# A change to a kernel

A Trainium2 kernel in Tile. Each change is traced through the code before it is run; then its result is given, and at the end why.

## The inputs

From the reference program:

~~~python
D_MODEL = 1024
BATCH = 1
SEQ = 2048
DEPTH = 1
N_MIXERS = 3
HEAD_DIM = 64
N_HEADS = D_MODEL // HEAD_DIM
REL_BUCKETS = 32
REL_MAX_DIST = 2048
Q_BLOCK = 128
LN_EPS = 1e-5
GLA_HEADS = 4
GLA_DK = D_MODEL // 2 // GLA_HEADS
GLA_DV = D_MODEL // GLA_HEADS
GLA_GATE_RANK = 16
GLA_TAU = 16.0
GLA_CHUNK = 64
GLA_IN = 2 * GLA_HEADS * GLA_DK + 2 * GLA_HEADS * GLA_DV + GLA_GATE_RANK
NSA_KV_GROUPS = 4
NSA_Q_PER_KV = N_HEADS // NSA_KV_GROUPS
CMP_LEN = 32
CMP_STRIDE = 16
CMP_HIDDEN = 256
SEL_LEN = 64
SEL_TOP = 16
WIN_LEN = 512
NSA_IN = N_HEADS * HEAD_DIM + 6 * NSA_KV_GROUPS * HEAD_DIM + 3 * N_HEADS
DIL_GROUPS = ((128, 1), (512, 4), (2048, 16))
DIL_IN = len(DIL_GROUPS) * 3 * N_HEADS * HEAD_DIM
D_FF = 2816
CONV_W = 3
DN_ALPHA = (2 * DEPTH) ** 0.25
DN_BETA = (8 * DEPTH) ** -0.25
kernel_name = "hybrid_gla_nsa_dilated_deepnorm"
_drawn_inputs = setup_inputs
def setup_inputs(seed: int = 0) -> dict:
    key = jax.random.key(seed)
    keys = iter(jax.random.split(key, 32))
    def nrm(shape, std):
        return std * jax.random.normal(next(keys), shape, jnp.float32)
    n_a, n_b, n_c = (len(range(m, DEPTH, N_MIXERS)) for m in range(N_MIXERS))
    D = D_MODEL
    hd = N_HEADS * HEAD_DIM
    return {
        'x': nrm((BATCH, SEQ, D), 1.0),
        'c': nrm((BATCH, D), 1.0),
        'rel_table': nrm((REL_BUCKETS, N_HEADS), 0.5),
        'mod_w': nrm((DEPTH, 2, D, 3 * D), 0.5 * D ** -0.5),
        'mod_b': nrm((DEPTH, 2, 3 * D), 0.02),
        'ln_g': 1.0 + nrm((DEPTH, 2, D), 0.02),
        'ln_b': nrm((DEPTH, 2, D), 0.02),
        'gla_w_in': nrm((n_a, D, GLA_IN), D ** -0.5),
        'gla_w_a2': nrm((n_a, GLA_GATE_RANK, GLA_HEADS * GLA_DK), GLA_GATE_RANK ** -0.5),
        'gla_b_a': nrm((n_a, GLA_HEADS * GLA_DK), 0.1),
        'gla_norm_g': 1.0 + nrm((n_a, GLA_DV), 0.02),
        'gla_w_o': nrm((n_a, GLA_HEADS * GLA_DV, D), DN_BETA * (GLA_HEADS * GLA_DV) ** -0.5),
        'nsa_w_in': nrm((n_b, D, NSA_IN), D ** -0.5),
        'nsa_cmp_pe': nrm((n_b, 2, CMP_LEN, HEAD_DIM), 0.1),
        'nsa_cmp_w1': nrm((n_b, 2, CMP_LEN * HEAD_DIM, CMP_HIDDEN), (CMP_LEN * HEAD_DIM) ** -0.5),
        'nsa_cmp_b1': nrm((n_b, 2, CMP_HIDDEN), 0.02),
        'nsa_cmp_w2': nrm((n_b, 2, CMP_HIDDEN, HEAD_DIM), CMP_HIDDEN ** -0.5),
        'nsa_w_o': nrm((n_b, hd, D), DN_BETA * hd ** -0.5),
        'dil_w_in': nrm((n_c, D, DIL_IN), D ** -0.5),
        'dil_w_o': nrm((n_c, hd, D), DN_BETA * hd ** -0.5),
        'ffn_w_up': nrm((DEPTH, D, 2 * D_FF), D ** -0.5),
        'ffn_conv_w': nrm((DEPTH, CONV_W, D_FF), CONV_W ** -0.5),
        'ffn_conv_b': nrm((DEPTH, D_FF), 0.02),
        'ffn_w_down': nrm((DEPTH, D_FF, D), DN_BETA * D_FF ** -0.5),
    }
def setup_inputs(seed=0):
    import zlib
    import numpy as np
    out = dict(_drawn_inputs(seed))
    spreads = {}
    factors = {'gla_b_a': 3.161, 'gla_norm_g': 21.464, 'ffn_conv_b': 8.0}
    for name, (base, spread) in spreads.items():
        noise = np.random.default_rng([zlib.crc32(name.encode()), seed]).standard_normal(out[name].shape)
        drawn = base * np.exp(spread * noise) if base else spread * noise
        out[name] = __import__('jax').numpy.asarray(drawn.astype(out[name].dtype))
    for name, factor in factors.items():
        out[name] = (out[name] * factor).astype(out[name].dtype)
    return out
~~~

## The kernel

This version passes the check below. Parts that the changes do not touch are left out, as marked.

~~~python
from contextlib import ExitStack
import concourse.bass as bass
import concourse.tile as tile
from concourse import mybir
from concourse.masks import make_identity
from concourse._compat import with_exitstack
F32 = mybir.dt.float32
F32R = mybir.dt.float32r
U32 = mybir.dt.uint32
AF = mybir.ActivationFunctionType
ALU = mybir.AluOpType
PSUM = bass.MemoryType.PSUM
DRAM = bass.MemoryType.DRAM
P = 128
D = 1024
S = 2048
KT = D // P
NH = 4
DV = 256
TB = 512
NTB = S // TB
CH = 64
DFF = 2816
NJ = DFF // P
HALF = 1024
NP = NJ // 2
AHEAD = 2
SPIN = (20, 6, 9)
KEEP = [2] * 10 + [1] * 4 + [0] * 10 + [1] * 8
ALPHA = 2.0 ** 0.25
EPS = 1e-5
QSCALE = 128 ** -0.5
@with_exitstack
def kernel_body(
    ctx: ExitStack,
    tc: tile.TileContext,
    x: bass.AP,
    xT: bass.AP,
    cT: bass.AP,
    mws: bass.AP,
    mwg: bass.AP,
    mbs: bass.AP,
    mbg: bass.AP,
    lncol: bass.AP,
    lnrow: bass.AP,
    wab: bass.AP,
    wa: bass.AP,
    wa2: bass.AP,
    ba: bass.AP,
    ng: bass.AP,
    wup: bass.AP,
    cw: bass.AP,
    cb: bass.AP,
    wdn: bass.AP,
    out: bass.AP,
):
    nc = tc.nc
    load = nc.sync.dma_start
    store = nc.sync.dma_start
    const = ctx.enter_context(tc.tile_pool(name="const", bufs=1))
    smp = ctx.enter_context(tc.tile_pool(name="smp", bufs=6))
    rawp = ctx.enter_context(tc.tile_pool(name="rawp", bufs=4))
    hlp = ctx.enter_context(tc.tile_pool(name="hlp", bufs=4))
    t2p = ctx.enter_context(tc.tile_pool(name="t2p", bufs=5))
    zp = ctx.enter_context(tc.tile_pool(name="zp", bufs=4))
    ps = ctx.enter_context(tc.tile_pool(name="ps", bufs=1, space=PSUM))
    dram = ctx.enter_context(tc.tile_pool(name="dram", bufs=1, space=DRAM))
    def order(later, earlier):
        tc.add_manual_dep(later.ins, earlier.ins.name,
                          mybir.DependencyInfo(mybir.DependencyClass.NoSync, mybir.DependencyReason.DATA),
                          reason="issue order")
    def load_later(dst, src):
        order(load(dst, src), stream_loads[-1])
    def psum(tag, bufs=1):
        return ps.tile([P, 512], F32, tag=tag, name="ps_" + tag, bufs=bufs)
    def raw_tile(name="raw"):
        return rawp.tile([P, 1024], F32, tag="raw", name=name)
    def z_tile(name="z"):
        return zp.tile([P, 1024], F32, tag="z", name=name)
    turn = [0]
    def hl_tile(tag=None):
        if tag is None:
            tag = ("h0", "h1", "h2", "h2")[turn[0] % 4]
            turn[0] += 1
        return hlp.tile([P, 2, 1024], F32R, tag=tag, name="hl", bufs=2 if tag == "h2" else 1)
    def act_tile(name):
        return actp.tile([P, 2, 512], F32R, tag="act", name=name)
    def split(h, l, src, lsrc=None):
        if "last" in accs:
            order(nc.scalar.copy(h, src), accs["last"])
        else:
            nc.scalar.copy(h, src)
        return nc.vector.tensor_tensor(l, src if lsrc is None else lsrc, h.bitcast(F32), op=ALU.subtract)
    def mm3(po, a, b, first, last, resumed=False):
        nc.tensor.matmul(po, a[0], b[0], start=first, stop=False, skip_group_check=resumed)
        nc.tensor.matmul(po, a[0], b[1], start=False, stop=False, skip_group_check=resumed)
        return nc.tensor.matmul(po, a[1], b[0], start=False, stop=last, skip_group_check=resumed)
    stream = []
    issued = []
    stream_loads = []
    taken = [0]
    ahead = [0]
    loaded = []
    accs = {}
    def load_unit():
        raw = raw_tile()
        stream_loads.append(load(raw, stream[len(stream_loads)][0]))
        loaded.append(raw)
    def issue(n):
        while len(issued) < min(n, len(stream)):
            src, fold, keep_in, kept = stream[len(issued)]
            if kept is not None:
                hl = hl_tile()
                stream_loads.append(load(hl.bitcast(F32), kept))
                issued.append(hl)
                continue
            if not loaded:
                load_unit()
            raw = loaded.pop(0)
            if fold is not None:
                fold(raw)
            hl = hl_tile()
            split(hl[:, 0], hl[:, 1], raw)
            if keep_in is not None:
                store(keep_in, hl.bitcast(F32))
            issued.append(hl)
    def unit():
        n = taken[0]
        taken[0] += 1
        issue(n + 1 + ahead[0])
        return issued[n]
    c_sb = const.tile([P, KT], F32, name="c_sb")
    load(c_sb, cT)
    mbs_sb = const.tile([P, 2, KT, 2], F32, name="mbs_sb")
    load(mbs_sb, mbs)
    cs = const.tile([P, KT], F32, name="cs")
    nc.scalar.activation(cs, c_sb, AF.Silu)
    nc.vector.tensor_scalar(mbs_sb[:, :, :, 1], mbs_sb[:, :, :, 1], 1.0, None, op0=ALU.add)
    ones = const.tile([P, P], F32, name="ones")
    nc.vector.memset(ones, 1.0)
    one = ones[:, 0:1]
    still = const.tile([P, 256], F32R, name="still")
    nc.vector.memset(still.bitcast(F32), 1.0)
    mhalf = const.tile([P, 4], F32, name="mhalf")
    nc.vector.memset(mhalf, -0.5)
    def rsqrt_eps(o, i):
        nc.gpsimd.tensor_scalar(o, i, EPS, None, op0=ALU.add)
        nc.gpsimd.tensor_tensor(o, o, mhalf[:, 0:o.shape[1]], op=ALU.pow)
    ident = const.tile([P, P], F32, name="ident")
    make_identity(nc, ident)
    maskf = const.tile([P, P], F32, name="maskf")
    nc.gpsimd.memset(maskf, 1.0)
    nc.gpsimd.affine_select(out=maskf, in_=maskf, pattern=[[1, P]], compare_op=ALU.is_ge, fill=0.0,
                            base=0, channel_multiplier=-1)
    mask = maskf.bitcast(U32)
    md = const.tile([P, 2, KT, 2], F32, name="md")
    lnc = const.tile([P, 2, KT], F32, name="lnc")
    ba_sb = const.tile([P, NH], F32, name="ba_sb")
    ng_sb = const.tile([P, 2], F32, name="ng_sb")
    cw_sb = const.tile([P, NJ, 3], F32, name="cw_sb")
    cb_sb = const.tile([P, NJ], F32, name="cb_sb")
    halo = const.tile([P, NJ, 2], F32, name="halo")
    A2 = const.tile([P, KT], F32, name="A2")
    B2 = const.tile([P, KT], F32, name="B2")
    zn_d = [dram.tile([P, D], F32, name=f"zn_d{i}") for i in range(S // P)]
    hc_d = [[dram.tile([P, NP, 512], F32, name=f"hc_d{h}_{i}") for i in range(7)] for h in range(2)]
    wc_d = [dram.tile([P, NP, 512], F32, name=f"wc_d{i}") for i in range(7)]
    wh_d = [dram.tile([P, 2, 1024], F32, name=f"wh_d{j}") for j in range(NJ)]
    ws_d = [dram.tile([P, 2, 512], F32, name=f"ws_d{j}") for j in range(NJ)]
    xt_d = [[[dram.tile([P, 1024], F32, name=f"xt_d{h}_{i}_{r}") for r in range(2)] for i in range(7)] for h in range(2)]
    wq_d = [dram.tile([P, 2, 1024], F32, name=f"wq_d{n}") for n in range(32)]
    xm2_d = [[dram.tile([P, 2, TB], F32, name=f"xm2_d{t}_{k}") for k in range(4)] for t in range(NTB)]
    G2_d = dram.tile([P, D], F32, name="G2_d")
    def mod_cols(s, pr, qs, raws=None, after=None, rows=range(KT)):
        if raws is None:
            raws = {}
            for q in qs:
                raws[q] = raw_tile("mraw")
                load(raws[q], mws[s, pr, q])
        for dk in rows:
            if dk // 2 not in qs:
                continue
            wk = raws[dk // 2][:, dk % 2 * 512:dk % 2 * 512 + 512]
            sc = cs[:, dk:dk + 1]
            if dk == 0:
                accs[s, pr] = t2p.tile([P, 512], F32, tag="t2", name="macc")
                i = nc.vector.tensor_scalar(accs[s, pr], wk, sc, None, op0=ALU.mult)
                if after is not None:
                    order(i, after)
            else:
                acc = accs[s, pr]
                accs["last"] = nc.vector.scalar_tensor_tensor(acc, wk, sc, acc, op0=ALU.mult, op1=ALU.add)
    def mod_rows_pe(pr, raws, rows, pm):
        for c in range(4):
            for dk in rows:
                wk = raws[dk // 2][:, dk % 2 * 512 + c * P:dk % 2 * 512 + c * P + P]
                mm = nc.tensor.matmul(pm[:, 4 + c:5 + c], wk, cs[:, dk:dk + 1], start=dk == rows[0], stop=dk == rows[-1])
        return mm
    def mod_fin(s, pr, pm=None):
        acc = accs.pop((s, pr))
        o = md[:, s, 2 * pr:2 * pr + 2]
        b = mbs_sb[:, s, 2 * pr:2 * pr + 2]
        if pm is None:
            pm = psum("w", 4)
        else:
            nc.vector.tensor_tensor(o, pm[:, 4:8].rearrange("p (k c) -> p k c", k=2), b, op=ALU.add)
            b = o
        for c in range(4):
            mm = nc.tensor.matmul(pm[:, c:c + 1], acc[:, c * P:c * P + P], one, start=True, stop=True)
        nc.vector.tensor_tensor(o, pm[:, 0:4].rearrange("p (k c) -> p k c", k=2), b, op=ALU.add)
        return mm
    def gate_step(s, dk, gs):
        if dk == 0:
            gs["acc"] = actp.tile([P, D], F32, tag="act", name="gacc")
        acc = gs["acc"]
        raw = raw_tile("graw")
        load(raw, mwg[s, dk])
        if dk == 0:
            nc.vector.tensor_scalar(acc, raw, cs[:, 0:1], None, op0=ALU.mult)
        else:
            nc.vector.scalar_tensor_tensor(acc, raw, cs[:, dk:dk + 1], acc, op0=ALU.mult, op1=ALU.add)
    def gate_end(s, G, gs):
        load(G, mbg[s:s + 1].partition_broadcast(P))
        for hf in range(2):
            pm = psum("w", 4)
            sl = slice(hf * 512, hf * 512 + 512)
            nc.tensor.matmul(pm, ones, gs["acc"][:, sl], start=True, stop=True)
            nc.vector.scalar_tensor_tensor(G[:, sl], pm, 1.0, G[:, sl], op0=ALU.add, op1=ALU.add)
    X_AT = ((0, 0), (1, 0), (1, 1), (0, 1))
    def x_raw(hf, n, pr, r):
        half, b = X_AT[n]
        load(r, xm2_d[2 * hf + b][2 * half + pr].rearrange("p k t -> p (k t)"))
    def x_pre(hf, pr):
        b11, b21, b22, b12 = [z_tile("xp") for _ in range(4)]
        for n, r in ((0, b11), (3, b12), (2, b22), (1, b21)):
            x_raw(hf, n, pr, r)
        sub = lambda o, a, b: nc.vector.tensor_tensor(o, a, b, op=ALU.subtract)
        sub(b11, b12, b11)
        store(xt_d[hf][4][pr], b11)
        sub(b12, b22, b12)
        store(xt_d[hf][6][pr], b12)
        sub(b22, b22, b11)
        store(xt_d[hf][5][pr], b22)
        sub(b21, b21, b22)
        store(xt_d[hf][3][pr], b21)
    PROD = (0, 1, 5, 6, 4, 3, 2)
    def u_tile(up, name="U"):
        return up.tile([P, 1032], F32, tag="U", name=name, bufs=2)
    def x_stage(up, hf, i):
        raws = []
        for pr in range(2):
            if hf == 0 and i in PROD[:4]:
                r = u_tile(up, "xs")[:, 0:1024]
            else:
                r = z_tile("xs")
            if i < 3:
                x_raw(hf, i, pr, r)
# ... lines 258 to 261 left out
    def x_tile(pool, i):
        tag = "xa" if i in PROD[:4] else "xb"
        return pool.tile([P, 2, 1024], F32R, tag=tag, name="xc", bufs=8 if tag == "xa" else 6)
    def x_fill(pool, X, i, raws, tiles=()):
        X[i] = []
        for pr in range(2):
            t = tiles[pr] if tiles else x_tile(pool, i)
            split(t[:, 0], t[:, 1], raws[pr])
            for k in range(2):
                X[i].append((t[:, 0, k * 512:k * 512 + 512], t[:, 1, k * 512:k * 512 + 512]))
    steps = {}
    pos = [0]
    def at_unit(u, fn, *a):
        steps.setdefault(u, []).append((fn, a))
    def tick():
        u = pos[0]
        pos[0] += 1
        for fn, a in steps.pop(u, []):
            fn(*a)
    pad = ctx.enter_context(tc.tile_pool(name="pad", bufs=1, side="right"))
    pad.tile([P, 56], F32, name="pad")
    gp = ctx.enter_context(tc.tile_pool(name="gp", bufs=1, side="right"))
    if True:
        abx, actx = ExitStack(), ExitStack()
        ab = abx.enter_context(tc.tile_pool(name="ab", bufs=1, reuse_waits="tile"))
        actp = actx.enter_context(tc.tile_pool(name="actp", bufs=16, side="right", reuse_waits="tile"))
        xrow = x.rearrange("(t p) d -> t p d", p=P)
        def make_xm(tb):
            xm = []
            for pr in range(4):
                raw = raw_tile("xraw")
                load(raw, xT[tb, pr])
                for k in range(2):
                    kt = 2 * pr + k
                    r = raw[:, k * 512:k * 512 + 512]
                    nc.vector.tensor_scalar(r, r, md[:, 0, kt, 1:2], md[:, 0, kt, 0:1], op0=ALU.mult, op1=ALU.add)
                    t = act_tile("xm")
                    split(t[:, 0], t[:, 1], r)
                    xm.append(t)
            return xm
        G1 = gp.tile([P, D], F32, tag="G", name="G1")
        def fold_G1(half):
            def f(raw):
                rv = raw.rearrange("p (k c) -> p k c", k=2)
                g = G1[:, None, half * 512:half * 512 + 512].to_broadcast([P, 2, 512])
                nc.gpsimd.tensor_tensor(rv, rv, g, op=ALU.mult)
            return f
        start = {}
        def start_loads(pr):
            w = [actp.tile([P, 1024], F32, tag="act", name="mraw") for q in range(4)]
            for q in range(4):
                load(w[q], mws[0, pr, q])
            xr = z_tile("xraw")
            load(xr, xT[0, pr])
            start[pr] = w, xr
        for n in (4, 5, 0, 1, 2, 3, *range(6, 32)):
            stream.append((wab[n], None if n < 24 else fold_G1((n - 24) // 4), wq_d[n] if KEEP[n] == 0 else None, None))
        start_loads(0)
        war = t2p.tile([P, KT, 16], F32, tag="t2", name="war")
        load(war, wa)
        for n in range(3):
            load_unit()
        start_loads(1)
        def spin(n, pm, after=None):
            for _ in range(n):
                mm = nc.tensor.matmul(pm[:, 256:512], still[:, 0:P], still, start=True, stop=True)
                if after is not None:
                    order(mm, after)
                after = mm
            return after
        pm0 = psum("w", 4)
        spin(SPIN[0], pm0)
        mod_cols(0, 0, range(4), start[0][0], rows=range(5))
        acc_last = accs["last"]
        spin(SPIN[1], pm0, mod_rows_pe(0, start[0][0], (5, 6, 7), pm0))
        load(ba_sb, ba)
        load(ng_sb, ng)
        waw = ab.tile([P, KT, 96], F32R, name="waw")
        for r in range(3):
            order(nc.scalar.copy(waw[:, :, r * 32:r * 32 + 16], war), acc_last)
            nc.vector.tensor_tensor(waw[:, :, r * 32 + 16:r * 32 + 32], war,
                                    waw[:, :, r * 32:r * 32 + 16].bitcast(F32), op=ALU.subtract)
        w2s = ab.tile([96, 512], F32R, name="w2s")
        def make_w2s():
            w2r = t2p.tile([96, 512], F32, tag="t2", name="w2r")
            load(w2r, wa2)
            order(nc.scalar.copy(w2s, w2r), accs["last"])
            nc.vector.tensor_tensor(w2s[64:96], w2r[64:96], w2s[64:96].bitcast(F32), op=ALU.subtract)
        smask = ab.tile([P, TB], F32, name="smask")
        nc.vector.memset(smask, 1.0)
        nc.vector.memset(smask.rearrange("p (c t) -> p c t", t=CH)[:, :, 0:1], 0.0)
        attm = [ab.tile([P, 2, P], F32, name=f"attm{i}") for i in range(2)]
        for t in attm:
            nc.vector.memset(t, 0.0)
        S32 = ab.tile([P, NH, DV], F32, name="S32")
        Shl = [None] * NH
        def mod2():
            nc.vector.tensor_tensor(A2, lnc[:, 0], md[:, 1, :, 1], op=ALU.mult)
            nc.vector.tensor_tensor(B2, lnc[:, 1], md[:, 1, :, 1], op=ALU.mult)
            nc.vector.tensor_tensor(B2, B2, md[:, 1, :, 0], op=ALU.add)
        for tb in range(1, NTB):
            for n in range(32):
                fold = None if n < 24 else fold_G1((n - 24) // 4)
                if KEEP[n] < tb:
                    stream.append((wab[n], None, None, wq_d[n]))
                else:
                    stream.append((wab[n], fold, wq_d[n] if KEEP[n] == tb else None, None))
        silu_done = []
        exp_done = []
        def decays(A3):
            ld = nc.scalar.preload_act_table_set("natural_log_exp_and_others")
            if silu_done:
                order(ld, silu_done[-1])
            res = []
            for h in range(NH):
                lg = psum("w", 4)
                nc.tensor.matmul(lg, w2s[:, h * P:h * P + P], A3, start=True, stop=True)
                bah = ba_sb[:, h:h + 1]
                az = t2p.tile([P, TB], F32, tag="t2", name="az")
                i0 = nc.scalar.activation(az, lg, AF.Abs, bias=bah)
                if h == 0:
                    order(ld, i0)
                mn = t2p.tile([P, TB], F32, tag="t2", name="mn")
                nc.vector.tensor_scalar(mn, lg, bah, 0.0, op0=ALU.add, op1=ALU.min)
                order(nc.scalar.activation(az, az, AF.Exp, scale=-1.0), ld)
                nc.scalar.activation(az, az, AF.Ln, bias=1.0)
                nc.vector.tensor_tensor(mn, mn, az, op=ALU.subtract)
                nc.vector.tensor_tensor_scan(az, smask, mn, 0.0, op0=ALU.mult, op1=ALU.add)
                E1 = ab.tile([P, TB], F32, tag="E", name="E1", bufs=8)
                E2 = ab.tile([P, TB], F32, tag="E", name="E2", bufs=8)
                nc.scalar.activation(E1, az, AF.Exp, scale=1.0 / 16.0)
                exp_done.append(nc.scalar.activation(E2, az, AF.Exp, scale=-1.0 / 16.0))
                el = smp.tile([P, 3, 4], F32, tag="el", name="el", bufs=6)
                ev = E1.rearrange("p (s c t) -> p s c t", s=4, c=2)
                nc.gpsimd.tensor_copy(el[:, 0], ev[:, :, 0, CH - 1])
                nc.gpsimd.tensor_copy(el[:, 2], ev[:, :, 1, CH - 1])
                nc.gpsimd.tensor_tensor(el[:, 1], el[:, 0], el[:, 2], op=ALU.mult)
                res.append((E1, E2, el))
            return res
        def mm_a(pa, xm, kts):
            for kt in kts:
                nc.tensor.matmul(pa[0:96], waw[:, kt], xm[kt][:, 0], start=kt == 0, stop=False)
                nc.tensor.matmul(pa[0:96], waw[:, kt], xm[kt][:, 1], start=False, stop=kt == KT - 1)
        def evac_a(pa):
            A3 = t2p.tile([96, TB], F32R, tag="t2", name="A3")
            nc.scalar.copy(A3, pa[0:96])
            nc.vector.tensor_tensor(A3[32:64], pa[32:64], A3[32:64].bitcast(F32), op=ALU.subtract)
            return A3
        def gemm_a(xm):
            pa = psum("w", 4)
            mm_a(pa, xm, range(KT))
            return evac_a(pa)
        def gemm_start():
            banks = [psum("mm", 4) for _ in range(4)]
            pq, pk, pa = psum("w", 4), psum("w", 4), psum("w", 4)
            fw = []
            xm = []
            def acc(pr, after):
                mod_cols(0, pr, range(4), start[pr][0], after)
            def make(pr):
                mm = mod_fin(0, pr, pm0 if pr == 0 else None)
                if pr == 0:
                    spin(SPIN[2], pm0, mm)
                for kt in (2 * pr, 2 * pr + 1):
                    r = start[pr][1][:, kt % 2 * 512:kt % 2 * 512 + 512]
                    nc.scalar.activation(r, r, AF.Identity, bias=md[:, 0, kt, 0:1], scale=md[:, 0, kt, 1:2])
                    t = act_tile("xm")
                    done = split(t[:, 0], t[:, 1], r)
                    xm.append(t)
                return done
            fw.append(unit())
            done = make(0)
            accs["last"] = done
            fw.append(unit())
            issue(3)
            for pr in range(4):
                if pr < 3:
                    load_unit()
                    if pr < 2:
                        start_loads(pr + 2)
                    acc(pr + 1, done)
                for po, w in ((pq, fw[0]), (pk, fw[1])):
                    wv = w.rearrange("p s (k c) -> p s k c", k=KT)
                    for kt in (2 * pr, 2 * pr + 1):
                        mm3(po, (wv[:, 0, kt], wv[:, 1, kt]), (xm[kt][:, 0], xm[kt][:, 1]), kt == 0, kt == KT - 1)
                if pr < 3:
                    done = make(pr + 1)
                mm_a(pa, xm, (2 * pr, 2 * pr + 1))
                if pr == 2:
                    make_w2s()
                if pr < 3:
                    issue(4 + pr)
                v_part(banks, pr, xm)
            accs.clear()
            ahead[0] = AHEAD
            issue(6 + AHEAD)
            v = evac_v(banks)
            for _ in range(4):
                tick()
            return xm, evac_a(pa), v, pq, pk
        def v_part(banks, u, xm):
            w = unit()
            wv = w.rearrange("p s (k c) -> p s k c", k=2)
            for t in range(4):
                tk = slice(t * P, t * P + P)
                for k in range(2):
                    kt = 2 * u + k
                    mm3(banks[t], (xm[kt][:, 0, tk], xm[kt][:, 1, tk]), (wv[:, 0, k], wv[:, 1, k]),
                        kt == 0, kt == KT - 1)
        def evac_v(banks):
            v = []
            for t in range(4):
                vt = act_tile("v")
                split(vt[:, 0], vt[:, 1], banks[t])
                v.append(vt)
            return v
        def gemm_v(xm, tick):
            banks = [psum("mm", 4) for _ in range(4)]
            for u in range(4):
                v_part(banks, u, xm)
                if u < 3:
                    tick()
            v = evac_v(banks)
            tick()
            return v
        def gemm_f(xm):
            w = unit()
            wv = w.rearrange("p s (k c) -> p s k c", k=KT)
            po = psum("mm", 4)
            for kt in range(KT):
                mm3(po, (wv[:, 0, kt], wv[:, 1, kt]), (xm[kt][:, 0], xm[kt][:, 1]), kt == 0, kt == KT - 1)
            return po
        def gemm_q(xm, E, tick, pq=None):
            E1, E2, el = E
            pq = gemm_f(xm) if pq is None else pq
            Q32 = ab.tile([P, 4, 192], F32, tag="Q32", name="Q32")
            qv = pq.rearrange("p (s c t) -> p s c t", s=4, c=2)
            ev = E1.rearrange("p (s c t) -> p s c t", s=4, c=2)
# ... lines 500 to 503 left out
            Q = ab.tile([P, 2, 4, 192], F32R, tag="Q", name="Q", bufs=2)
            split(Q[:, 0], Q[:, 1], Q32)
            tick()
            return Q
        def gemm_k(xm, E, tick, pk=None):
            E1, E2, el = E
            pk = gemm_f(xm) if pk is None else pk
            KI32 = t2p.tile([P, TB], F32, tag="t2", name="KI32")
            nc.vector.tensor_tensor(KI32, pk, E2, op=ALU.mult)
            KI = zp.tile([P, 2, 512], F32R, tag="z", name="KI")
            split(KI[:, 0], KI[:, 1], KI32)
            kk = KI32.rearrange("p (s c t) -> p s c t", s=4, c=2)
            for c in range(2):
# ... lines 517 to 520 left out
        def gemm_r(xm, tick):
            pr = gemm_f(xm)
            t = ab.tile([P, TB], F32, tag="sr", name="sr", bufs=4)
            a = nc.scalar.activation(t, pr, AF.Silu)
            order(a, exp_done[-1])
            silu_done.append(a)
            tick()
            return t
        def head_a(H):
# ... lines 530 to 532 left out
            KTt = zp.tile([P, 2, 512], F32R, tag="z", name="KTt")
            split(KTt[:, 0], KTt[:, 1], pt)
            H["KT"] = KTt
            KI, Q = H["KI"], H["Q"]
            H["at"] = []
            for g in range(2):
# ... lines 539 to 548 left out
                at = ab.tile([P, 2, 2, P], F32R, tag="at", name="at", bufs=2)
                split(at[:, 0], at[:, 1], am)
                H["at"].append(at)
        def head_b(H):
# ... lines 553 to 555 left out
            for g in range(2):
                pst = psum("w", 4)
                for i in range(2):
                    s = 2 * g + i
                    H["S"].append(Shl[h])
                    if H["last"] and s == 3:
                        continue
                    tk = slice(s * P, s * P + P)
                    po = pst[:, i * DV:i * DV + DV]
                    mm3(po, (KTt[:, 0, tk], KTt[:, 1, tk]), (v[s][:, 0, vs], v[s][:, 1, vs]), True, True)
                for i in range(2):
                    s = 2 * g + i
                    if H["last"] and s == 3:
                        continue
                    po = pst[:, i * DV:i * DV + DV]
# ... lines 571 to 575 left out
                    st1 = ab.tile([P, 2, DV], F32R, tag="Shl", name="Shl", bufs=8)
                    split(st1[:, 0], st1[:, 1], S32[:, h])
                    Shl[h] = st1
                    if i == 0:
                        H["S"][-1] = st1
        def head_c(H):
            h, v, Q = H["h"], H["v"], H["Q"]
            vs = slice((h % 2) * DV, (h % 2) * DV + DV)
            on = zp.tile([P, 4, DV], F32, tag="z", name="on")
            ss = smp.tile([P, 4], F32, tag="ss", name="ss")
            for g in range(2):
# ... lines 587 to 595 left out
                sq = t2p.tile([P, DV], F32, tag="t2", name="sq")
                for i in range(2):
                    s = 2 * g + i
                    nc.scalar.activation(sq, po[:, i * DV:i * DV + DV], AF.Square, scale=1.0 / 16.0,
                                         accum_out=ss[:, s:s + 1])
                gs = slice(2 * g, 2 * g + 2)
                rsqrt_eps(ss[:, gs], ss[:, gs])
                for i in range(2):
                    s = 2 * g + i
                    nc.scalar.activation(on[:, s], po[:, i * DV:i * DV + DV], AF.Copy, scale=ss[:, s:s + 1])
            H["on"] = on
        def head_d(H):
            on = H["on"]
            for e in range(2):
                pt = psum("w", 4)
                for s in range(4):
                    nc.tensor.transpose(pt[:, s * P:s * P + P], on[:, s, e * P:e * P + P], ident)
                sr = H["sr"][e]
                nc.vector.scalar_tensor_tensor(sr, pt, ng_sb[:, e:e + 1], sr, op0=ALU.mult, op1=ALU.mult)
                gt = act_tile("gated")
                split(gt[:, 0], gt[:, 1], sr)
                H["gated"].append(gt)
        def load_z(tb):
            zs = []
            for t in range(4):
                z = z_tile()
                load(z, xrow[tb * 4 + t])
                zs.append(z)
            return zs
        def out_proj(tb, half, gated, zs, tick):
            cs_ = slice(half * 512, half * 512 + 512)
            banks = [psum("mm", 4) for _ in range(4)]
            for u in range(4):
                w = unit()
                wv = w.rearrange("p s (k c) -> p s k c", k=2)
                for t in range(4):
                    tk = slice(t * P, t * P + P)
                    for k in range(2):
                        kt = 2 * u + k
                        mm3(banks[t], (gated[kt][:, 0, tk], gated[kt][:, 1, tk]), (wv[:, 0, k], wv[:, 1, k]),
                            kt == 0, kt == KT - 1)
                if u < 3:
                    tick()
# ... lines 639 to 645 left out
        def ln1_out(tb, zs, kts, after=None):
            for kt in kts:
                pt = psum("w", 4)
                for t in range(4):
                    tr = nc.tensor.transpose(pt[:, t * P:t * P + P], zs[t][:, kt * P:kt * P + P], ident)
                    if after is not None:
                        order(tr, after)
                xt = t2p.tile([P, TB], F32, tag="t2", name="xt")
                if after is not None:
                    nc.scalar.activation(xt, pt, AF.Identity, bias=B2[:, kt:kt + 1], scale=A2[:, kt:kt + 1])
                else:
                    nc.vector.tensor_scalar(xt, pt, A2[:, kt:kt + 1], B2[:, kt:kt + 1], op0=ALU.mult, op1=ALU.add)
                store(xm2_d[tb][kt // 2][:, kt % 2], xt)
        def normalise(z):
            st = smp.tile([P, 2, 6], F32, tag="bst", name="bst")
            for i in range(2):
                nc.vector.bn_stats(st[:, i], z[:, i * 512:i * 512 + 512])
            mv = smp.tile([P, 2], F32, tag="mv", name="mv")
            nc.vector.bn_aggr(mv, st)
            rs = smp.tile([P, 2], F32, tag="rs", name="rs")
            rsqrt_eps(rs[:, 0:1], mv[:, 1:2])
            nc.gpsimd.tensor_scalar(rs[:, 1:2], mv[:, 0:1], rs[:, 0:1], -1.0, op0=ALU.mult, op1=ALU.mult)
            nc.scalar.activation(z, z, AF.Identity, bias=rs[:, 1:2], scale=rs[:, 0:1])
        nxt = {}
        def next_xm(tb):
            nxt["xm"] = make_xm(tb)
        def next_a():
            nxt["A3"] = gemm_a(nxt["xm"])
        def next_decays():
            nxt["E"] = decays(nxt["A3"])
        gs1, gs2 = {}, {}
        def gate2():
            G2t = actp.tile([P, D], F32, tag="act", name="G2t")
            gate_end(1, G2t, gs2)
            store(G2_d, G2t)
            load(cw_sb, cw)
            load(cb_sb, cb)
        for tb in range(NTB):
            last = tb + 1 == NTB
            b = 32 * tb
            gated = []
            Hs = [dict(h=h, last=last, gated=gated) for h in range(NH)]
            for i, u in ((0, 6), (1, 8), (2, 18), (3, 20)):
                at_unit(b + u, head_a, Hs[i])
# ... lines 690 to 708 left out
            if tb == 2:
                at_unit(b + 4, x_pre, 0, 0)
                at_unit(b + 13, x_pre, 0, 1)
            if not last:
                at_unit(b + 25, next_xm, tb + 1)
                at_unit(b + 28, next_a)
# ... lines 715 to 721 left out
            E = nxt["E"]
            for pr in range(2):
                v = v0 if pr == 0 else gemm_v(xm, tick)
                for h in (2 * pr, 2 * pr + 1):
                    H = Hs[h]
# ... lines 727 to 733 left out
            zs = load_z(tb)
            if not last:
                at_unit(b + 32 + 2, ln1_out, tb, zs, range(0, 4))
                at_unit(b + 32 + 3, ln1_out, tb, zs, range(4, 8))
            out_proj(tb, 0, gated, zs, tick)
            if last:
                abx.close()
                up = ctx.enter_context(tc.tile_pool(name="up", bufs=1, reuse_waits="tile"))
# ... lines 742 to 745 left out
            out_proj(tb, 1, gated, zs, tick)
            if last:
                zs_last = zs
            else:
                xm = nxt["xm"]
        actx.close()
    def mmk(po, w, x, first):
        n = len(w)
        for k in range(n):
            mm = mm3(po, w[k], x[k], first and k == 0, k == n - 1, not first)
        return mm
    def add(eng, o, a, b, op=ALU.add):
        return eng.tensor_tensor(o, a, b, op=op)
    SUB = ALU.subtract
    ur = ctx.enter_context(tc.tile_pool(name="ur", bufs=1, side="right", reuse_waits="tile"))
    if True:
        lo, hi = slice(0, 512), slice(512, 1024)
        def w_load(hf, j):
            wu, wg = raw_tile("wu"), raw_tile("wg")
            load(wu, wup[2 * j])
            load(wg, wup[2 * j + 1])
            return dict(hf=hf, j=j, wu=wu, wg=wg)
        def w_sums1(W):
            if W["hf"] == 0:
                W["s3"] = t2p.tile([P, 512], F32, tag="t2", name="s3")
                add(nc.vector, W["s3"], W["wu"][:, lo], W["wg"][:, lo], SUB)
            add(nc.vector, W["wg"][:, lo], W["wg"][:, lo], W["wg"][:, hi])
        def w_h0(W):
            W["h0"] = hl_tile("h0")
            split(W["h0"][:, 0], W["h0"][:, 1], W["wu"])
        def w_sums2(W):
            if W["hf"] == 0:
                add(nc.vector, W["wu"][:, lo], W["wg"][:, lo], W["wu"][:, lo], SUB)
                add(nc.vector, W["wu"][:, hi], W["wu"][:, hi], W["wu"][:, lo], SUB)
        def w_h2(W):
            W["h2"] = hl_tile("h2")
            if W["hf"] == 0:
                split(W["h2"][:, 0], W["h2"][:, 1], W["wu"])
                store(wh_d[W["j"]], W["h2"].bitcast(F32))
            else:
                load(W["h2"].bitcast(F32), wh_d[W["j"]])
        def w_h3(W):
            W["h3"] = ur.tile([P, 2, 512], F32R, tag="h3", name="h3")
            if W["hf"] == 0:
                split(W["h3"][:, 0], W["h3"][:, 1], W["s3"])
                store(ws_d[W["j"]], W["h3"].bitcast(F32))
            else:
                load(W["h3"].bitcast(F32), ws_d[W["j"]])
        def w_h1(W):
            W["h1"] = hl_tile("h1")
            split(W["h1"][:, 0], W["h1"][:, 1], W["wg"])
        WHERE = (("h0", 0), ("h0", 1), ("h2", 1), ("h1", 1), ("h1", 0), ("h2", 0), ("h3", 0))
        def prod(st, i, po, first):
            h, half = WHERE[i]
            t = st["W"][h]
            w = [(t[:, 0, half * 512 + k * P:half * 512 + k * P + P],
                  t[:, 1, half * 512 + k * P:half * 512 + k * P + P]) for k in range(4)]
            mm = mmk(po, w, st["X"][i], first)
            if st["refill"] is not None:
                x_fill(up if i in PROD[:4] else ur, st["refill"], i, ahead_x.pop(0))
                if len(nextx) > 0:
                    ahead_x.append(x_stage(up, 1, nextx.pop(0)))
            return mm
        def keep(po, name):
            t = t2p.tile([P, 512], F32, tag="t2", name=name)
            return t, nc.scalar.copy(t, po)
        def hid_tile(name):
            return ur.tile([P, 512], F32, tag="hid", name=name, bufs=6)
        def conv_a(U, b, j):
            ct = hid_tile("ct")
            o = 512 * b
            nc.scalar.activation(ct, U[:, o + 2:o + 514], AF.Identity, bias=cb_sb[:, j:j + 1], scale=cw_sb[:, j, 2:3])
            return ct
        def conv_b(ct, U, b, j):
            o = 512 * b
            for i in (1, 0):
                nc.vector.scalar_tensor_tensor(ct, U[:, o + i:o + i + 512], cw_sb[:, j, i:i + 1], ct,
                                               op0=ALU.mult, op1=ALU.add)
        def silu(ct, after):
            a = nc.scalar.activation(ct, ct, AF.Silu)
            if after is not None:
                order(a, after)
        held = []
        def hid_out(hf, j, h0, h1):
            m = j // 2
            o = hc_d[hf]
            if j % 2 == 0:
                store(o[0][:, m], h0)
                held.append((h0, h1))
                return
            a11, a21 = held.pop()
            a12, a22 = h0, h1
            store(o[1][:, m], a12)
            store(o[3][:, m], a22)
# ... lines 840 to 845 left out
        def hid_late():
            if late:
                o, m, a11, a12, a22 = late.pop()
                add(nc.vector, a22, a22, a11, SUB)
                store(o[5][:, m], a22)
                add(nc.vector, a12, a12, a22, SUB)
                store(o[2][:, m], a12)
        wd = []
        def down_fold(m):
            for n in range(2):
                r = z_tile("wd")
                load(r, wdn[2 * m + n])
                wd.append(r)
            for r in wd:
                add(nc.vector, r, r, G2, ALU.mult)
        def down_sums(m):
# ... lines 862 to 866 left out
            t3 = t2p.tile([P, 512], F32, tag="t2", name="wt3")
# ... lines 868 to 875 left out
        def prev_gate(p):
            prod(p, 3, p["pa"], False)
            add(nc.vector, p["h0"], p["h0"], p["pa"], ALU.mult)
        def prev_up(p):
            prod(p, 2, p["pc"], False)
            add(nc.vector, p["U"][:, 514:1026], p["pc"], p["u2"])
            if p["hf"] == 0:
                nc.gpsimd.tensor_copy(halo[:, p["j"]], p["U"][:, 1024:1026])
            p["h1"] = conv_a(p["U"], 1, p["j"])
        def prev_end(p, after):
            silu(p["h1"], after)
            add(nc.vector, p["h1"], p["h1"], p["g1"], ALU.mult)
            hid_out(p["hf"], p["j"], p["h0"], p["h1"])
        W = w_load(0, 0)
        w_sums1(W)
# ... lines 891 to 895 left out
        for pr in range(2):
            t = x_tile(ur, 4)
            for k in range(2):
                r = hid_tile("xs")
                load(r, xt_d[0][4][pr][:, k * 512:k * 512 + 512])
                h = t[:, :, k * 512:k * 512 + 512]
                split(h[:, 0], h[:, 1], r)
                X0[4].append((h[:, 0], h[:, 1]))
        def start_rest(last_mm):
            ln1_out(NTB - 1, zs_last, range(8), last_mm)
            for i in (3, 2):
                x_fill(ur, X0, i, x_stage(up, 0, i))
        nextx, ahead_x = list(PROD), []
        todo = {6: [(x_pre, 1, 0)], 9: [(x_pre, 1, 1)]}
        G2 = gp.tile([P, D], F32, tag="G", name="G2")
        load(G2, G2_d)
        prev = None
        for n in range(2 * NJ):
# ... lines 914 to 931 left out
            U = st["U"] = u_tile(up)
# ... lines 933 to 938 left out
            add(nc.vector, U[:, 2:514], pb, p1)
            st["h0"] = conv_a(U, 0, j)
            if Wn is not None:
                w_h0(Wn)
            conv_b(st["h0"], U, 0, j)
            prod(st, 5, pa, False)
            st["u2"], u2i = keep(pa, "u2")
            silu(st["h0"], u2i)
            if Wn is not None:
                w_sums2(Wn)
# ... lines 949 to 952 left out
            if prev is not None:
                conv_b(prev["h1"], prev["U"], 1, prev["j"])
            prod(st, 6, pa, False)
            u3, u3i = keep(pa, "u3")
# ... lines 957 to 971 left out
        prev_up(prev)
        conv_b(prev["h1"], prev["U"], 1, prev["j"])
        prev_end(prev, None)
        hid_late()
    outr = out.rearrange("(t p) d -> t p d", p=P)
    ORDER = (0, 1, 4, 5, 6, 3, 2)
    def row(i):
        if i < 2:
            r = gp.tile([P, D], F32, tag="G", name="row0") if i == 0 else ur.tile([P, D], F32, tag="h3", name="row1")
            load(r, lnrow[i:i + 1].partition_broadcast(P))
            nc.vector.tensor_scalar(r, r, ALPHA, None, op0=ALU.mult)
            return r
        hs = []
        for half in range(2):
            hs.append(ur.tile([P, 512], F32, tag="hid", name=f"row{i}", bufs=6))
            load(hs[-1], lnrow[i:i + 1, half * 512:half * 512 + 512].partition_broadcast(P))
        return hs
# ... lines 989 to 991 left out
    def d_load():
        p, i, g = groups[len(dloaded)]
        n = min(2, NP - g)
        got = []
        for d in (hc_d[p][i], wc_d[i]):
            flip[0] += 1
            r = raw_tile() if flip[0] % 2 else z_tile("draw")
            load(r[:, 0:n * 512], d[:, g:g + n].rearrange("p a c -> p (a c)"))
            got.append(r)
        dloaded.append((n, got))
    def d_split():
        n, raws = dloaded[len(dready)]
        got = []
        for k, r in enumerate(raws):
            if len(dready) % 3 == 2 and len(dready) > 2:
                use = hl_tile()
            else:
                use = up.tile([P, 2, 1024], F32R, tag="xa", name="dhl", bufs=8)
            split(use[:, 0, 0:n * 512], use[:, 1, 0:n * 512], r[:, 0:n * 512])
            got.append(use)
        dready.append(got)
    def d_get(q):
        while len(dloaded) < min(q + 4, len(groups)):
            d_load()
        while len(dready) < min(q + 3, len(groups)):
            d_split()
        return dready[q]
    acc, acct = {}, {}
    def init_acc(p, b, t):
        if t % 2 == 0:
            acct[p, b, t // 2] = ur.tile([P, 2, D], F32, tag="xb", name="acc", bufs=6)
        a = acct[p, b, t // 2][:, t % 2]
        load(a, zn_d[p * 8 + b * 4 + t])
        nc.vector.tensor_tensor(a, a, rows[0], op=ALU.mult)
        nc.vector.tensor_tensor(a, a, rows[1], op=ALU.add)
        acc[p, b, t] = a, smp.tile([P, 4], F32, tag="lsm", name="lsm", bufs=15)
    def ln2(p, b, t):
        a, sm = acc.pop((p, b, t))
        nc.gpsimd.tensor_tensor(sm[:, 2:3], sm[:, 0:1], sm[:, 1:2], op=ALU.add)
        nc.gpsimd.tensor_scalar(sm[:, 2:3], sm[:, 2:3], -1.0 / D, None, op0=ALU.mult)
        sq = u_tile(up, "sq")
        nc.scalar.activation(sq[:, 0:1024], a, AF.Square, bias=sm[:, 2:3], accum_out=sm[:, 3:4])
        ys = []
        for half in range(2):
            cs_ = slice(half * 512, half * 512 + 512)
            y = t2p.tile([P, 512], F32, tag="t2", name="y")
# ... lines 1038 to 1047 left out
    INTO = {0: ("A", 0, 0, False), 1: ("C", 0, 0, True), 4: ("C", 1, 1, False), 5: ("A", 0, 1, False),
# ... lines 1049 to 1053 left out
    for p in range(2):
        bank = {"A": [None] * 4, "C": [None] * 4}
        for i in ORDER:
# ... lines 1057 to 1061 left out
            def mms(t, gi, got):
                n = min(2, NP - 2 * gi)
                h, w = got
                for k in range(n):
                    o = k * 512
                    mm3(bank[kind][t], (h[:, 0, o + t * P:o + t * P + P], h[:, 1, o + t * P:o + t * P + P]),
                        (w[:, 0, o:o + 512], w[:, 1, o:o + 512]),
                        fresh and gi == 0 and k == 0, gi == ng - 1 and k == n - 1, not fresh)
            def evict(t):
                a, sm = acc[p, b, t]
                acc_out = {"accum_out": sm[:, half:half + 1]} if whole else {}
                nc.vector.scalar_tensor_tensor(a[:, cs_], bank[kind][t], 1.0, a[:, cs_],
                                               op0=ALU.mult, op1=ALU.add, **acc_out)
                if outer:
                    ln2(p, b, t)
                elif i in (3, 2):
                    work.append((ln2, p, b, t))
# ... lines 1079 to 1113 left out
    for pr in range(2):
# ... lines 1115 to 1138 left out
def kernel(**inputs):
# ... lines 1140 to 1146 left out
    for name, a in _layout(inputs).items():
        a = _np.ascontiguousarray(a)
        arrays[f"in_{name}_dram"] = a
        args.append(nc.dram_tensor(f"in_{name}_dram", a.shape, _mybir.dt.from_np(a.dtype), kind="ExternalInput").ap())
    args.append(nc.dram_tensor("out_0_dram", (S, D), _mybir.dt.float32, kind="ExternalOutput").ap())
# ... lines 1152 to 1156 left out
~~~

## The check

Each version is built for the chip and then run in the instruction-level simulator with its race detector on. The run must end, and the outputs must be finite and agree with the reference within bounds. A version can fail by a data race, a semaphore race, a deadlock, NaN or inf, wrong values, a read of memory that it has not written, or a refusal by the build. The simulator fills memory that was never written with NaN and refuses most reads of bytes that still belong to an earlier tile. Tile gives a tile its slot at its first write; tiles of one tag take their slots in the order in which the code first writes them, while other ready work may be reordered; a deadlock over slots is found when the kernel is built.

## Change 1, to the kernel above

~~~diff
--- before.py
+++ after.py
@@ -25,7 +25,7 @@
 HALF = 1024
 NP = NJ // 2
 AHEAD = 2
-SPIN = (20, 6, 9)
+SPIN = (22, 3, 9)
 KEEP = [2] * 10 + [1] * 4 + [0] * 10 + [1] * 8
 ALPHA = 2.0 ** 0.25
 EPS = 1e-5
@@ -120,7 +120,7 @@
             if fold is not None:
                 fold(raw)
             hl = hl_tile()
-            split(hl[:, 0], hl[:, 1], raw)
+            accs["hl"] = split(hl[:, 0], hl[:, 1], raw)
             if keep_in is not None:
                 store(keep_in, hl.bitcast(F32))
             issued.append(hl)
@@ -203,7 +203,8 @@
         if pm is None:
             pm = psum("w", 4)
         else:
-            nc.vector.tensor_tensor(o, pm[:, 4:8].rearrange("p (k c) -> p k c", k=2), b, op=ALU.add)
+            i = nc.vector.tensor_tensor(o, pm[:, 4:8].rearrange("p (k c) -> p k c", k=2), b, op=ALU.add)
+            order(i, accs["last"])
             b = o
         for c in range(4):
             mm = nc.tensor.matmul(pm[:, c:c + 1], acc[:, c * P:c * P + P], one, start=True, stop=True)
@@ -337,10 +338,11 @@
         load(ba_sb, ba)
         load(ng_sb, ng)
         waw = ab.tile([P, KT, 96], F32R, name="waw")
-        for r in range(3):
-            order(nc.scalar.copy(waw[:, :, r * 32:r * 32 + 16], war), acc_last)
-            nc.vector.tensor_tensor(waw[:, :, r * 32 + 16:r * 32 + 32], war,
-                                    waw[:, :, r * 32:r * 32 + 16].bitcast(F32), op=ALU.subtract)
+        def make_waw(after):
+            for r in range(3):
+                order(nc.scalar.copy(waw[:, :, r * 32:r * 32 + 16], war), after)
+                nc.vector.tensor_tensor(waw[:, :, r * 32 + 16:r * 32 + 32], war,
+                                        waw[:, :, r * 32:r * 32 + 16].bitcast(F32), op=ALU.subtract)
         w2s = ab.tile([96, 512], F32R, name="w2s")
         def make_w2s():
             w2r = t2p.tile([96, 512], F32, tag="t2", name="w2r")
@@ -424,7 +426,10 @@
                     spin(SPIN[2], pm0, mm)
                 for kt in (2 * pr, 2 * pr + 1):
                     r = start[pr][1][:, kt % 2 * 512:kt % 2 * 512 + 512]
-                    nc.scalar.activation(r, r, AF.Identity, bias=md[:, 0, kt, 0:1], scale=md[:, 0, kt, 1:2])
+                    if kt == 1:
+                        nc.vector.tensor_scalar(r, r, md[:, 0, kt, 1:2], md[:, 0, kt, 0:1], op0=ALU.mult, op1=ALU.add)
+                    else:
+                        nc.scalar.activation(r, r, AF.Identity, bias=md[:, 0, kt, 0:1], scale=md[:, 0, kt, 1:2])
                     t = act_tile("xm")
                     done = split(t[:, 0], t[:, 1], r)
                     xm.append(t)
@@ -433,19 +438,20 @@
             done = make(0)
             accs["last"] = done
             fw.append(unit())
+            make_waw(done)
             issue(3)
             for pr in range(4):
                 if pr < 3:
                     load_unit()
                     if pr < 2:
                         start_loads(pr + 2)
-                    acc(pr + 1, done)
+                    acc(pr + 1, accs["hl"])
                 for po, w in ((pq, fw[0]), (pk, fw[1])):
                     wv = w.rearrange("p s (k c) -> p s k c", k=KT)
                     for kt in (2 * pr, 2 * pr + 1):
                         mm3(po, (wv[:, 0, kt], wv[:, 1, kt]), (xm[kt][:, 0], xm[kt][:, 1]), kt == 0, kt == KT - 1)
                 if pr < 3:
-                    done = make(pr + 1)
+                    accs["last"] = make(pr + 1)
                 mm_a(pa, xm, (2 * pr, 2 * pr + 1))
                 if pr == 2:
                     make_w2s()
~~~

### Trace

1. The hunks, in order.
- `SPIN` changes from (20, 6, 9) to (22, 3, 9). It affects the count of filler matmuls into `pm0[:, 256:512]`, in one bank of PSUM tag "w".
- `issue` stores the subtract returned by `split` as `accs["hl"]`. The tiles are hl tiles, tags "h0", "h1", "h2".
- `mod_fin` adds an issue edge from the first bias add (`pm[:, 4:8]`) to `accs["last"]`, for pr = 0 only.
- The `waw` fill moves into `make_waw(after)`. It touches `war` (tag "t2", 5 slots) and `waw` (pool ab, one slot).
- In `make`, the affine for kt == 1 moves from ScalarE to VectorE, on half of a z tile.
- `gemm_start` calls `make_waw(done)` after the second `unit()`, passes `accs["hl"]` to `acc`, and writes the result of `make(pr + 1)` into `accs["last"]`.

2. `SPIN`. `spin` issues n matmuls with start=True, stop=True, reading only `still`, which a memset fills beforehand. The first spin is 22 long and has no outside predecessor. The second is 3 long and follows the last matmul of `mod_rows_pe`. The third follows the last matmul of `mod_fin`. Does a changed count break an accumulation? Per the Trainium skill's PSUM page, a first_mm matmul clears the bits of the whole bank on its quadrants and leaves the data alone. The groups that must survive are the four three-step groups of `mod_rows_pe`. The three later fillers are chained after that group's last matmul by `order(mm, after)`, and the 22 earlier ones are emitted before it and write the same tile. Only the counts differ, and no operand or column range moves.

3. `order(i, accs["last"])` in `mod_fin`. Does the key exist when pr = 0 is finished? `mod_cols(0, 0, range(4), start[0][0], rows=range(5))` sets it at dk = 1..4. `fw.append(unit())` before `make(0)` does not change it. `accs.pop((s, pr))` removes only the tuple key. Both instructions are on VectorE, and the dk = 4 accumulate needs nothing from the bias add. The edge points backwards in the code and closes no loop. The second add, `pm[:, 0:4] + b` with b = o, reads and writes the same md slice elementwise, as before.

4. `make_waw`. Who writes `waw` before its first read? `mm_a` reads `waw[:, kt]` inside the pr loop, and `make_waw(done)` is emitted ahead of that loop. `war` is held longer: t2 order is war, macc0, then macc1 from `acc(1)`. With five slots, war and macc0 take two, and the reads that release war come before macc1 in the code. The copies wait for `done`, the last subtract of `make(0)`, which depends on neither `waw` nor `war`. The function is a closure defined in the enclosing scope before `gemm_start` runs, so the name resolves.

5. The kt == 1 affine. `nc.vector.tensor_scalar(r, r, md[:, 0, kt, 1:2], md[:, 0, kt, 0:1], op0=ALU.mult, op1=ALU.add)` computes r·scale + bias, the same expression as the Identity activation. All operands are fp32 SBUF, the scalars are [P, 1] and share a dtype, as the Trainium skill's VectorE page requires of two pointer scalars. Input and output coincide exactly. `md` was written by `mod_fin` in the same `make`, and Tile adds the wait. The values stay right.

6. Which instruction is `accs["hl"]` on each trip? `hl_tile()` cycles through h0, h1, h2, h2, with one slot for h0, one for h1 and two for h2. During `gemm_start`, `ahead[0]` is 0 until after the loop.
- First `unit()`: issued[0] in h0, which is fw[0].
- Second `unit()`: issued[1] in h1, which is fw[1].
- `issue(3)`: issued[2] in the first h2 slot, so hl = split 2.
- pr = 0: `acc(1, split 2)`, then `make(1)`, `issue(4)`: issued[3] in the second h2 slot, hl = split 3.
- pr = 1: `acc(2, split 3)`, then `make(2)`, `issue(5)`: issued[4] in h0, hl = split 4.
- pr = 2: `acc(3, split 4)`, then `make(3)`, `issue(6)`: issued[5] in h1.
- pr = 3: no `acc`, no `make`.

7. Can split 4 run before `acc(3)`? Its tile uses tag h0, and `bufs=2 if tag == "h2" else 1` gives that tag a single slot, held by fw[0]. The slot is released after the last reader of fw[0]. The readers are `for po, w in ((pq, fw[0]), (pk, fw[1]))` with `for kt in (2 * pr, 2 * pr + 1)`, so the last ones are kt = 6 and 7 at pr = 3. Split 4 therefore needs the pr = 3 matmuls of `pq` to finish.

8. What do the pr = 3 matmuls need? They read xm[6] and xm[7], produced by `make(3)`. `make(3)` calls `mod_fin(0, 3)`, whose matmuls read the accumulator `accs[0, 3]`. That accumulator's first write is the dk = 0 `tensor_scalar` in `mod_cols(0, 3, ...)`, and `order(i, after)` now places it behind `after` = split 4. The full ring:
- macc3 at dk = 0 waits for the subtract of split 4 (issue edge);
- split 4 waits for slot h0 (release of fw[0]);
- the release waits for the `pq` matmuls at kt = 6, 7;
- those wait for xm[6], xm[7];
- those wait for `md` columns of pr = 3, hence for macc3.

9. Did the earlier version have the same ring? There, `acc(3, done)` took `done` from `make(2)`, which needs macc2, start[2] and md, and no hl tile. Split 4 could wait for the slot while macc3 and `make(3)` went ahead, since other ready work may be reordered past it. v_part(2), which reads issued[4], was also free to fall behind the pr = 3 matmuls of `pq`. The replaced argument is what removes that freedom. Could the NoSync edge be harmless, being without a semaphore? Both ends are VectorE instructions and the edge fixes their issue order, so the scheduler cannot put macc3 ahead of a subtract that itself cannot be given a slot.

10. Do the other new orderings matter? At pr = 1 the target is split 3, in a free second h2 slot, with its raw tile from the pr = 0 `load_unit`; this is satisfiable. `accs["last"] = make(pr + 1)` makes later hl copies follow the last xm split; at pr = 1 that is `make(2)`, which is reachable. Neither closes a loop. `accs.clear()` afterwards drops both keys, and the printed code does not read `accs["hl"]` again after it.

11. Weighing. The left-out lines of `gemm_q`, `gemm_k`, `head_a` and others do not touch this ring, since every link is in printed lines. The values in steps 2 to 5 hold, and no space grows. The ring of step 8 does not depend on the schedule: no order of ready instructions escapes it, because h0 has one slot and the edge is explicit. The expected first failure is a deadlock over slot h0, found while the kernel is built.

Verdict before the run: it deadlocks (chance of passing: 4 in 100).

### Result

The version deadlocked.

~~~text
DeadlockException: Deadlock detected!
Tile hl_539 (needed by I-540, InstTensorCopy from kernel.py::90) is waiting for a slot of tag 'h0' of pool 'hlp' (bufs=1); all of that tag's slots are held by hl_372.
Tile ps_mm_799 (needed by I-800, InstMatmult from kernel.py::95) is waiting for a slot of tag 'mm' of pool 'ps' (bufs=4); all of that tag's slots are held by ps_mm_365, ps_mm_366, ps_mm_367, ps_mm_368.
Tile graw_863 (needed by I-864, InstDMACopy from kernel.py::218) is waiting for a slot of tag 'raw' of pool 'rawp' (bufs=4); all of that tag's slots are held by graw_791, raw_488, raw_566, raw_794.
If the tiles on a line above must be live at the same time, raise bufs= for their tag or give some of them another tag.
  line 1158, in kernel: with _tile.TileContext(nc) as tc:
~~~

## Trying a fix

Steps 7 and 8 found it. hl_539, needed by I-540 at line 90, is issued[4]; hl_372, the one holder of 'h0', is fw[0]. On trip 2, `acc` must start macc3 behind something already reachable: the last xm subtract of `make(2)`, kept in `accs["last"]`.

~~~diff
--- before.py
+++ after.py
@@ -446,5 +446,5 @@
                     if pr < 2:
                         start_loads(pr + 2)
-                    acc(pr + 1, accs["hl"])
+                    acc(pr + 1, accs["hl"] if pr < 2 else accs["last"])
                 for po, w in ((pq, fw[0]), (pk, fw[1])):
                     wv = w.rearrange("p s (k c) -> p s k c", k=KT)
~~~

macc3 now follows only make(2), so make(3), the matmuls at kt = 6 and 7 and the release of h0 can proceed, then split 4. Trips 0 and 1 keep splits 2 and 3, which use the two h2 slots. No tile is added. The remaining risk is a fault hidden behind the deadlock, such as the 22 fillers interleaving with the three-step groups in the bank of pm0; these fillers are emitted before the groups and write the same tile, so that seems unlikely. Chance of passing: 88 in 100.

The patched version passed the check.

The run confirms that the edge of trip 2 alone closed the ring; it was not run on a chip. The patch removes the ring itself: it moves one issue edge to another target and leaves the number of edges as it was. It gives up one part: macc3 again follows `make(2)`, not split 4. A second h0 slot would be another place, at 8 KiB per partition; it was not tried, and no run shows whether it fits. No run tested the kept hunks singly.

## Why change 1 failed

The deciding rule, that a tile waits at its first write for a slot of its tag, comes from the message and the check's text. If no other slot of the tag can come free, an issue edge may not put work that the release of that slot needs behind the same first write.

On a chip. The build stops while the instructions are being ordered, so no program exists and nothing reaches a chip.

The trace in hindsight. The forecast was right, and its cause is the real one. Steps 6 to 8 decided it. Step 9 is loose in one place: the slot is given at the first write of the tile, which is the ScalarE copy named in the message as I-540, and the subtract at the end of the edge waits for that copy. Step 9's account of why `done` was safe matches the code, and the patched version goes back to that order for macc3. Its pass supports steps 2 to 5, whose changes it keeps together: the spin counts, the `mod_fin` edge, `make_waw` and the VectorE affine. It also agrees with step 10, since it keeps the edges behind splits 2 and 3.

To carry over. When an issue-order edge is retargeted to an instruction that writes a pooled tile, or that depends on such a write, work out that tile's tag and slot on each trip. Where the slot is still held, check that no use of the tile in it that must come before its release depends on the instruction being ordered.
